# A change to a kernel

A Trainium2 kernel in Tile. Each change is traced through the code before it is run; then its result is given, and at the end why.

## The inputs

From the reference program:

~~~python
D_MODEL = 1024
BATCH = 1
SEQ = 256
DEPTH = 4
N_MIXERS = 3
EPS = 1e-6
N_GLA = (DEPTH + 2) // 3
N_SGU = (DEPTH + 1) // 3
N_FOX = DEPTH // 3
GLA_HEADS = 4
GLA_DK = D_MODEL // (2 * GLA_HEADS)
GLA_DV = D_MODEL // GLA_HEADS
GLA_KD = GLA_HEADS * GLA_DK
GLA_VD = GLA_HEADS * GLA_DV
GLA_RANK = 16
GLA_NORMALIZER = 16.0
GLA_CHUNK = 64
GLA_IN = 2 * GLA_KD + 2 * GLA_VD + GLA_RANK
SGU_WIDTH = D_MODEL
SGU_GROUPS = 4
SGU_GDIM = SGU_WIDTH // SGU_GROUPS
SGU_CHUNK = 128
SGU_IN = 3 * SGU_WIDTH
FOX_HEADS = 16
FOX_DH = 64
FOX_AD = FOX_HEADS * FOX_DH
FOX_BLOCK = 128
FOX_IN = 4 * FOX_AD + FOX_HEADS
FORGET_BIAS_INIT = 2.0
DEPTH_2 = 1
D_CONV = D_MODEL
CONV_WIDTH = 3
HEAD_DIM = 64
HEADS_PER_GROUP = 8
DILATED_GROUPS = ((128, 1), (512, 4), (2048, 16))
N_ATTN_HEADS = HEADS_PER_GROUP * len(DILATED_GROUPS)
D_ATTN = N_ATTN_HEADS * HEAD_DIM
D_ATTN_OUT = HEADS_PER_GROUP * HEAD_DIM
BLOCK = 128
ROT_DIM = HEAD_DIM // 4
ROPE_THETA = 500000.0
PEER_HEADS = 8
def setup_inputs(seed=0):
    out = dict(first_inputs(seed))
    for name, value in second_inputs(seed + 1).items():
        if name != "x":
            out[name + "_2"] = value
    return out
def setup_inputs(seed=0):
    import zlib
    import numpy as np
    out = dict(_drawn_inputs(seed))
    spreads = {}
    factors = {'fox_b_f': 2.865,
     'norm_mix_2': 15.166,
     'gate_bias_2': 33.517,
     'norm_ffn_2': 112.72,
     'final_norm_2': 185.467,
     'peer_w_query_2': 2.916,
     'peer_sub_keys_2': 2.883,
     'peer_down_2': 3.521,
     'peer_up_2': 2.864,
     'w_attn_out_2': 4.625}
    for name, (base, spread) in spreads.items():
        noise = np.random.default_rng([zlib.crc32(name.encode()), seed]).standard_normal(out[name].shape)
        drawn = base * np.exp(spread * noise) if base else spread * noise
        out[name] = __import__('jax').numpy.asarray(drawn.astype(out[name].dtype))
    for name, factor in factors.items():
        out[name] = (out[name] * factor).astype(out[name].dtype)
    return out
~~~

## The kernel

This version passes the check below. Parts that the changes do not touch are left out, as marked.

~~~python
import math
from contextlib import ExitStack
import numpy as np
import concourse.bass as bass
from concourse import mybir
F32 = mybir.dt.float32
F32R = mybir.dt.float32r
I32 = mybir.dt.int32
U32 = mybir.dt.uint32
AF = mybir.ActivationFunctionType
ALU = mybir.AluOpType
AX = mybir.AxisListType
P = 128
S = 256
D = 1024
KT = D // P
NTB = S // P
EPS = 1e-6
NEG = -1.0e30
CH = 1024
RAW = 4
HIGH = 6
LEAD = 5
# ... lines 24 to 29 stand in the diff
COLS = {}
def _layout():
    o = 0
    for name, n in [("g_pre", 32), ("g_post", 32), ("b_mod", 96), ("c", 8), ("b_a", 8),
                    ("g_head", 16), ("gate_bias", 16), ("conv_w", 24), ("norm_mix", 8),
                    ("norm_ffn", 8), ("g_q", 1), ("g_k", 1), ("b_f", 1)]:
        COLS[name] = o
        o += n
    return o
NCOLS = _layout()
def build(nc, tc, I, out, dbg=None):
    with ExitStack() as ctx:
        ctx.enter_context(tc.manual_schedule())
# ... lines 43 to 54 stand in the diff
    tt = nc.vector.tensor_tensor
    ts = nc.vector.tensor_scalar
    stt = nc.vector.scalar_tensor_tensor
    mm = nc.tensor.matmul
    def pj():
        return ps_j.tile([P, 512], F32, tag="pj", name="pj")
    def pm():
        return ps_m.tile([P, 512], F32, tag="pm", name="pm")
    def flat(ap):
        return ap.rearrange("p a b -> p (a b)")
    tasks, later = [], []
    def add(gen, to=tasks):
        to.append(gen)
    def tick():
        for g in list(tasks):
            try:
                next(g)
            except StopIteration:
                tasks.remove(g)
        tick_later()
    def drain():
        while tasks:
            tick()
    def tick_later():
        for g in list(later):
            try:
                next(g)
            except StopIteration:
                later.remove(g)
        return bool(later)
# ... lines 85 to 96 stand in the diff
        nc.gpsimd.memset(r, 0.0)
    rows_i = [0]
    def col(name, i=0, n=1):
        o = COLS[name] + i
        return cols[:, o:o + n]
    sc = const.tile([P, KT], F32, name="sc")
    act(sc, col("c", 0, 8), AF.Silu)
    LN_EXP, EXP_TANH, SILU_SIN = "natural_log_exp_and_others", "exp_and_others", "silu_and_others"
    warm = nc.scalar.preload_act_table_set
    warm(LN_EXP)
    plan = []
    def plan_fm(t, n, nk=KT):
        plan.extend((t[c], nk) for c in range(n))
    def plan_tm(t, n):
        plan.extend((t[g, c], 2) for g in range(n) for c in range(4))
    for l in range(4):
        if l in (0, 3):
            j = l // 3
            plan_tm(I["gla_v"][j], 2)
            plan_fm(I["gla_qk"][j], 8)
            plan_fm(I["gla_z"][j], 8)
            plan_fm(I["gla_out"][j], 8)
        elif l == 1:
            plan_tm(I["sgu_v"], 2)
            plan_fm(I["sgu_uz"], 16)
            plan_fm(I["sgu_out"], 8)
        else:
            plan_tm(I["fox_qkv"], 6)
            plan_fm(I["fox_z"], 8)
            plan_fm(I["fox_out"], 8)
    plan_tm(I["hyb_qkv"], 9)
    plan_fm(I["hyb_fm"], 40)
    plan_fm(I["hyb_conv"], 8)
    plan_fm(I["hyb_attn"], 4, 4)
    plan_fm(I["hyb_out"], 8)
    first_query = len(plan)
    plan_fm(I["w_query"], 16)
    raw, parts = {}, {}
    nxt_w = [0]
    def w_load(i):
        if i < len(plan):
            raw[i] = wpool.tile([P, CH], F32, tag="wr", name="wr")
            nc.sync.dma_start(raw[i], plan[i][0])
    def w_split(i):
        if i >= len(plan):
            return
        w = raw.pop(i)
        wh = spool.tile([P, CH], F32R, tag="wh", name="wh")
        wl = spool.tile([P, CH], F32R, tag="wl", name="wl")
        act(wh, w, AF.Copy)
        c = POOL_COLS if i < first_query else 0
        if c:
            nc.gpsimd.tensor_tensor(wl[:, 0:c], w[:, 0:c], wh[:, 0:c].bitcast(F32), op=ALU.subtract)
        tt(wl[:, c:], w[:, c:], wh[:, c:].bitcast(F32), op=ALU.subtract)
        a = plan[i][1]
        parts[i] = (wh.rearrange("p (a b) -> p a b", a=a), wl.rearrange("p (a b) -> p a b", a=a))
        w_load(i + RAW)
    held = []
    def w_next(hold=False):
        i = nxt_w[0]
        nxt_w[0] += 1
        if hold:
            held.append(i + LEAD)
        else:
            w_split(i + LEAD)
        return parts.pop(i)
    def w_late():
        while held:
            w_split(held.pop(0))
    mods = {}
    mctx = ExitStack()
    mpool = mctx.enter_context(tc.tile_pool(name="mpool", bufs=3))
# ... lines 169 to 175 left out
    def m_load(i):
        if i < len(mchunks):
            l, part, kt = mchunks[i]
            if i < MFIRST and i % 2:
                mraw[i] = wpool.tile([P, D], F32, tag="wr", name="wm")
            else:
                mraw[i] = mpool.tile([P, D], F32, tag="wmod", name="wmod")
            nc.sync.dma_start(mraw[i], I["w_mod"][l, part, kt])
    def m_step():
# ... lines 185 to 189 left out
        w = mraw.pop(i)
        if kt == 0:
            mods[l, part, "acc"] = mpool.tile([P, D], F32, tag="macc", name="macc", bufs=2)
        acc = mods[l, part, "acc"]
        if i >= MFIRST:
            m_load(i + 2)
        if kt == 0:
            ts(acc, w, sc[:, 0:1], None, op0=ALU.mult)
        else:
            stt(acc, w, sc[:, kt:kt + 1], acc, op0=ALU.mult, op1=ALU.add)
        if kt == KT - 1:
            add(m_cols(l, part), later)
    def m_cols(l, part):
        acc = mods.pop((l, part, "acc"))
        mc = tiny.tile([P, 8], F32, tag=f"modc{part}", name="modc", bufs=2)
        mods[l, part] = mc
        for _ in range(0 if part == SHIFT else 3):
            yield
        p = pm()
        for g in range(2):
            mm(p[32 * g:32 * g + 32, :], ones[:, 0:32], acc[:, g * 512:(g + 1) * 512], start=True, stop=True)
        yield
        R = next_rows()
        act(R[0:64], p[0:64], AF.Copy)
        yield
        pc = pm()
        pcv = pc.rearrange("p (t g) -> p t g", g=P)
        for t in range(4):
            nc.tensor.transpose(pcv[:, t, 0:64], R[0:64, t * P:(t + 1) * P], ident[0:64, 0:64])
        tt(mc.rearrange("p (g t) -> p t g", t=4), pc.rearrange("p (t g r) -> p t g r", g=4, r=32)[:, :, 0:2, 0],
           col("b_mod", l * 24 + part * 8, 8).rearrange("p (g t) -> p t g", t=4), op=ALU.add)
        if part == SCALE:
            stt(mc, mc, 1.0, col("g_pre", l * 8, 8), op0=ALU.add, op1=ALU.mult)
        elif part == GATE:
            tt(mc, mc, col("g_post", l * 8, 8), op=ALU.mult)
    def mod_steps(per_tick):
        for n in per_tick:
            for _ in range(n):
# ... lines 228 to 232 left out
    def rsqrt(ss, n, scale, tag):
        v = tiny.tile([P, n], F32, tag=f"rv{tag}", name="rv")
        ts(v, ss, scale, EPS, op0=ALU.mult, op1=ALU.add)
        return power(v, n, tag)
    def power(v, n, tag):
        r = tiny.tile([P, n], F32, tag=f"rr{tag}", name="rr")
        nc.gpsimd.tensor_tensor(r, v, mhalf[:, 0:n], op=ALU.pow)
        return r
    def rowsum(p, g, sq, first, last):
        mm(p[32 * g:32 * g + 32, 0:S], ones[:, 0:32], sq, start=first, stop=last)
    def rows_to_cols(p, n):
        h = 32 * n
        R = next_rows()
        act(R[0:h, 0:S], p[0:h, 0:S], AF.Copy)
        pc = pm()
        pcv = pc[:, 0:2 * P].rearrange("p (t g) -> p t g", g=P)
        for tb in range(NTB):
            nc.tensor.transpose(pcv[:, tb, 0:h], R[0:h, tb * P:(tb + 1) * P], ident[0:h, 0:h])
        return pcv
    def bcast_rows(p, o, c0, c1):
        for tb, c in ((0, c0), (1, c1)):
            nc.tensor.transpose(p[:, o + tb * P:o + (tb + 1) * P], c.to_broadcast([P, P]), ident)
    def split(src, H, L):
        act(H, src, AF.Copy)
        tt(L, src, H.bitcast(F32), op=ALU.subtract)
    def new_h(full):
        h = npool.tile([P, KT, S], F32, tag="h", name="h") if full else None
        return h, npool.tile([P, KT, S], F32R, tag="hH", name="hH"), npool.tile([P, KT, S], F32R, tag="hL", name="hL")
    def make_h(rb, A, B, hs, before=None):
        h, hH, hL = hs
# ... lines 263 to 293 left out
    def proj_fm(n, H, L, consume, nk=KT, per_block=False, hold=False):
        nb = KT // nk
        for b in range(n * nb):
            if b % nb == 0:
                wh, wl = w_next(hold=hold and b == n * nb - 1)
# ... lines 299 to 312 left out
    def proj_tm(n, H, L, consume):
        for gi in range(n):
            ps = [pj() for _ in range(NTB)]
            for c in range(4):
                wh, wl = w_next()
# ... lines 318 to 355 left out
        tt(a, a, r1, op=ALU.mult)
        ms = tiny.tile([P, 2], F32, tag="s0", name="s0")
        tt(ms, a, s0[0], op=ALU.add)
# ... lines 359 to 375 left out
    def log_sigmoid(dst, raw_, bias, lp, shape, np_=P):
# ... lines 377 to 379 left out
        act(t1, t1, AF.Exp, scale=-1.0)
# ... lines 381 to 383 left out
        act(t1, t1, AF.Ln, bias=one_c[:np_])
        yield
        tt(dst, dst, t1, op=ALU.subtract)
    def gated(o, oH, oL, hH, hL, zt, ready, tanh=False):
        zs = {}
        def gate():
            last = None
            for b in range(KT):
# ... lines 392 to 397 left out
                last = b
# ... lines 399 to 410 left out
        proj_fm(8, hH, hL, c_z, per_block=True)
    def gla(l, hs, lp, nA, nB, nF):
        j = l // 3
        h, hH, hL = hs
# ... lines 415 to 433 left out
        def decay():
# ... lines 435 to 443 left out
            raws = []
            for hp in range(2):
                pl = pm()
                for m in range(2):
                    hd = hp * 2 + m
# ... lines 449 to 477 left out
        def c_q(c, p):
            stt(flat(q[:, 2 * c:2 * c + 2]), p, float(P) ** -0.5, flat(eq[0][:, 2 * c:2 * c + 2]),
                op0=ALU.mult, op1=ALU.mult)
# ... lines 481 to 503 left out
        def outs(hd):
# ... lines 505 to 507 left out
            for d in range(2):
                f0 = hd * 256 + d * P
                po = p[:, d * S:(d + 1) * S]
# ... lines 511 to 518 left out
        def mix():
# ... lines 520 to 538 left out
            for hp in range(2):
                rb = pm()
                for m in range(2):
                    hd = 2 * hp + m
# ... lines 543 to 552 left out
        gated(o, oH, oL, hH, hL, lp.tile([P, KT, S], F32, name="zt"), ready)
        drain()
        return out_proj(oH, oL, lp.tile([P, KT, S], F32, tag="v", name="pr"), l, nA, nB, nF)
    def sgu(l, hs, lp, nA, nB, nF):
        h, hH, hL = hs
# ... lines 558 to 574 left out
        def ln():
# ... lines 576 to 579 left out
            for tb in range(NTB):
                ts(v[:, tb], v[:, tb], nm[:, tb:tb + 1], None, op0=ALU.add)
                jk = lp.tile([P, D], F32, tag="jk", name="jk")
# ... lines 583 to 611 left out
        gated(u, oH, oL, hH, hL, lp.tile([P, KT, S], F32, name="zt"), ready)
        drain()
        return out_proj(oH, oL, lp.tile([P, KT, S], F32, tag="v", name="pr"), l, nA, nB, nF)
    def transpose_blocks(src, dst, nblk, scale, done=None):
# ... lines 616 to 631 left out
    def fox(l, hs, lp, nA, nB, nF):
        h, hH, hL = hs
# ... lines 634 to 682 left out
        def pair(blk):
            ps = [pm(), pm()]
# ... lines 685 to 692 left out
            for e in range(2):
# ... lines 694 to 700 left out
                for i, (_, o0, n) in enumerate(SP):
                    act(pr[:, o0:o0 + n], pr[:, o0:o0 + n], AF.Exp, scale=0.125, bias=st[:, 2 + i:3 + i],
                        accum_out=st[:, 4 + i:5 + i])
# ... lines 704 to 723 left out
            po = pm()
            for kb, o0, n in ((0, 0, S), (1, P, P)):
                for e in range(2):
                    hd = 2 * blk + e
# ... lines 728 to 741 left out
        gated(o, oH, oL, hH, hL, npool.tile([P, KT, S], F32, tag="h", name="zt"), ready, tanh=True)
        drain()
        return out_proj(oH, oL, lp.tile([P, KT, S], F32, tag="qkT", name="pr"), l, nA, nB, nF)
    def hybrid(hs):
        h, hH, hL = hs
        with tc.tile_pool(name="hyb", bufs=1) as lp:
# ... lines 748 to 775 left out
            def rotary(half):
                for tb in range(NTB):
# ... lines 778 to 782 left out
                    tt(w1[:, 0], t1, cs, op=ALU.mult)
                    tt(w1[:, 1], t2, sn, op=ALU.mult)
                    tt(w1[:, 2], t2, cs, op=ALU.mult)
                    tt(w1[:, 3], t1, sn, op=ALU.mult)
                    tt(t1, w1[:, 0], w1[:, 1], op=ALU.subtract)
                    tt(t2, w1[:, 2], w1[:, 3], op=ALU.add)
                    yield
                yield from transpose_blocks(qk[:, :, half * 1536:(half + 1) * 1536],
                                            qkT[:, 12 * half:12 * half + 12], 12, None)
            def mask():
                for _ in range(8):
                    yield
                nc.scalar.dma_start(msk, I["hyb_mask"])
            add(mask())
            add(angles())
            proj_tm(3, hH, hL, c_qk)
            add(rotary(0))
            proj_tm(3, hH, hL, lambda g, tb, p: c_qk(g + 3, tb, p))
# ... lines 801 to 803 left out
            proj_tm(3, hH, hL, c_v)
            aHL = npool.tile([P, 2, 4, S], F32R, tag="h", name="aHL")
            aH, aL = aHL[:, 0], aHL[:, 1]
            QB = ((0, 384), (384, 768))
            def pair(blk):
                prt = lp.tile([P, 2, 1152], F32, tag="prh", name="prh", bufs=2)
                prs = [prt[:, 0], prt[:, 1]]
                st = tiny.tile([P, 2, 2, 4], F32, tag="sth", name="sth")
                for g in range(3):
                    b = g * 4 + blk
                    ps = [pm(), pm()]
                    for o0, q0, n in ((0, 0, P), (P, P, S)):
                        for e in range(2):
                            rs = slice(e * 64, e * 64 + 64)
                            mm(ps[e][:, o0:o0 + n], qkT[rs, b, q0:q0 + P], qkT[rs, 12 + b, 0:n], start=True, stop=True)
                    for e in range(2):
                        for i, (o0, n, d0) in enumerate(((0, P, g * P), (P, S, 384 + g * S))):
                            nc.vector.tensor_tensor_reduce(out=prs[e][:, d0:d0 + n], in0=ps[e][:, o0:o0 + n],
                                                           in1=msk[:, d0:d0 + n], scale=1.0, scalar=-3.0e38,
                                                           op0=ALU.add, op1=ALU.max, accum_out=st[:, e, i, g:g + 1])
                    yield
                mx = tiny.tile([P, 2, 2], F32, tag="mxh", name="mxh")
                ls = tiny.tile([P, 2, 2], F32, tag="lsh", name="lsh")
                nc.vector.tensor_reduce(mx, st[:, :, :, 0:3], axis=AX.X, op=ALU.max)
                ts(mx, mx, -0.125, None, op0=ALU.mult)
                for e in range(2):
                    for i, (o0, n) in enumerate(QB):
                        act(prs[e][:, o0:o0 + n], prs[e][:, o0:o0 + n], AF.Exp, scale=0.125, bias=mx[:, e, i:i + 1],
                            accum_out=ls[:, e, i:i + 1])
                yield
                nc.vector.reciprocal(ls, ls)
                for e in range(2):
                    for i, (o0, n) in enumerate(QB):
                        ts(prs[e][:, o0:o0 + n], prs[e][:, o0:o0 + n], ls[:, e, i:i + 1], None, op0=ALU.mult)
                yield
                po = pm()
                def pv(g, pT):
                    for kb, o0, n in ((0, 0, S), (1, P, P)):
                        for e in range(2):
                            hd = g * 8 + 2 * blk + e
                            mm(po[e * 64:(e + 1) * 64, o0:o0 + n], v[:, kb, hd * 64:(hd + 1) * 64],
                               pT[e][:, kb * S:kb * S + n], start=(g == 0 and kb == 0), stop=(g == 2 and kb == 1))
                last = None
                for g in range(3):
                    pT = []
                    for e in range(2):
                        pt = pm()
                        nc.tensor.transpose(pt[:, 0:P], prs[e][:, g * P:(g + 1) * P], ident)
                        for kb in range(2):
                            o0 = 384 + g * S + kb * P
                            nc.tensor.transpose(pt[:, (1 + kb) * P:(2 + kb) * P], prs[e][:, o0:o0 + P], ident)
                        t = lp.tile([P, 384], F32, tag="pT", name="pT", bufs=4)
                        if e:
                            act(t, pt[:, 0:384], AF.Copy)
                        else:
                            nc.vector.tensor_copy(t, pt[:, 0:384])
                        pT.append(t)
                    if last is not None:
                        pv(g - 1, last)
                    last = pT
                    yield
                pv(2, last)
                split(po[:, 0:S], aH[:, blk], aL[:, blk])
# ... lines 867 to 870 left out
            def c_c(c, p):
                act(bcx[:, 2 * c:2 * c + 2], p.rearrange("p (a b) -> p a b", a=2), AF.Copy)
            def c_x(c, p):
                tt(z[:, 2 * c:2 * c + 2, 2:2 + S], bcx[:, 2 * c:2 * c + 2],
                   p.rearrange("p (a b) -> p a b", a=2), op=ALU.mult)
            def conv():
                for i in range(KT):
                    d = bcx[:, i]
                    ts(d, z[:, i, 0:S], col("conv_w", i), None, op0=ALU.mult)
                    stt(d, z[:, i, 1:S + 1], col("conv_w", 8 + i), d, op0=ALU.mult, op1=ALU.add)
                    stt(d, z[:, i, 2:S + 2], col("conv_w", 16 + i), d, op0=ALU.mult, op1=ALU.add)
                    if i % 2:
                        yield
            def pairs():
                for blk in range(4):
                    add(pair(blk))
                    for _ in range(5):
                        yield
            add(pairs())
            proj_fm(8, hH, hL, c_c)
            proj_fm(8, hH, hL, c_x)
            add(conv())
            gt = [None]
            def c_g(c, p):
                if c == 0:
                    gt[0] = lp.tile([P, 16, S], F32, tag="big24b", name="gt")
                for m in range(2):
                    i = 2 * c + m
                    act(gt[0][:, i], p[:, m * S:(m + 1) * S], AF.Sigmoid, bias=col("gate_bias", i))
            yt = {}
            def c_b(c, p):
                sl = slice(2 * c, 2 * c + 2)
                tt(bcx[:, sl], bcx[:, sl], p.rearrange("p (a b) -> p a b", a=2), op=ALU.mult)
            def y_split():
                yt["H"] = lp.tile([P, KT, S], F32R, tag="v", name="yH")
                yt["L"] = lp.tile([P, KT, S], F32R, tag="prh", name="yL", bufs=2)
                for c in range(4):
                    sl = slice(2 * c, 2 * c + 2)
                    split(bcx[:, sl], yt["H"][:, sl], yt["L"][:, sl])
                    yield
            proj_fm(8, hH, hL, c_b)
            drain()
            add(y_split())
            proj_fm(16, hH, hL, c_g)
            def c_yc(c, p):
                d = flat(gt[0][:, 2 * c:2 * c + 2])
                tt(d, d, p, op=ALU.mult)
            gH = npool.tile([P, KT, S], F32R, tag="hH", name="gH")
            gL = npool.tile([P, KT, S], F32R, tag="hL", name="gL")
            def c_ya(c, p):
                d = flat(gt[0][:, 8 + 2 * c:10 + 2 * c])
                e = flat(gt[0][:, 2 * c:2 * c + 2])
                tt(d, d, p, op=ALU.mult)
                tt(e, e, d, op=ALU.add)
                split(e, flat(gH[:, 2 * c:2 * c + 2]), flat(gL[:, 2 * c:2 * c + 2]))
            proj_fm(8, yt["H"], yt["L"], c_yc)
            proj_fm(4, aH, aL, c_ya, nk=4)
            pss = pm()
            def sums(i, sq):
                yield
                rowsum(pss, 0, sq[:, 0], i == 0, i == KT - 1)
            def c_o(i, p):
                tt(xT[:, i], xT[:, i], p, op=ALU.add)
                sq = work.tile([P, 3, S], F32, tag="sq", name="sq", bufs=2)
                act(sq[:, 0], xT[:, i], AF.Square)
                add(sums(i, sq))
            proj_fm(8, gH, gL, c_o, per_block=True)
            drain()
            st = rows_to_cols(pss, 1)
            r = rsqrt(st[:, :, 0], 2, 1.0 / D, "b")
            rb = pm()
            bcast_rows(rb, 0, r[:, 0:1], r[:, 1:2])
            hs2 = new_h(True)
            make_h(rb[:, 0:S], col("norm_ffn", 0, 8), None, hs2)
# ... lines 945 to 1096 stand in the diff
        m_load(i)
        if i == 3:
            nc.sync.dma_start(ident, I["ident"])
            nc.sync.dma_start(xT, I["x"])
            nc.sync.dma_start(tri, I["tri"])
    hs = new_h(True)
    h, hH, hL = hs
    def start():
        pss = pm()
        for kt in range(KT):
            sq = work.tile([P, 3, S], F32, tag="sq", name="sq", bufs=2)
            act(sq[:, 0], xT[:, kt], AF.Square)
            rowsum(pss, 0, sq[:, 0], kt == 0, kt == KT - 1)
        yield
        st = rows_to_cols(pss, 1)
        s0[0] = tiny.tile([P, 2], F32, tag="s0", name="s0")
        ts(s0[0], st[:, :, 0], 1.0 / D, EPS, op0=ALU.mult, op1=ALU.add)
        r0 = power(s0[0], 2, "b")
        yield
        rb0 = pm()
        bcast_rows(rb0, 0, r0[:, 0:1], r0[:, 1:2])
        while nxt_m[0] < MFIRST:
            yield
        for kt in range(KT):
            stt(h[:, kt], xT[:, kt], mods[0, SCALE][:, kt:kt + 1], rb0[:, 0:S], op0=ALU.mult, op1=ALU.mult)
# ... lines 1122 to 1135 left out
    while tick_later():
        pass
    B0 = mods[0, SHIFT]
    for kt in range(KT):
        act(hH[:, kt], h[:, kt], AF.Identity, bias=B0[:, kt:kt + 1])
        stt(hL[:, kt], h[:, kt], B0[:, kt:kt + 1], hH[:, kt].bitcast(F32), op0=ALU.add, op1=ALU.subtract)
        if kt in (2, 5):
            w_split(1 + kt // 2)
    for kt in range(KT):
        act(h[:, kt], h[:, kt], AF.Identity, bias=B0[:, kt:kt + 1])
    for c in range(4, LEAD):
        w_split(c)
    for l in range(4):
# ... lines 1149 to 1152 left out
        with tc.tile_pool(name=f"L{l}", bufs=1) as lp:
            hs = (gla, sgu, fox, gla)[l](l, hs, lp, nA, nB, l in (1, 2))
        if dbg == l:
            dump()
            mctx.close()
            return
    mctx.close()
# ... lines 1160 to 1163 left out
    peer(hs)
def layouts(inp):
    g = {k: np.asarray(v) for k, v in inp.items()}
    f32 = np.float32
    def colv(v):
        return v.reshape(-1, P).T
    def fm(w, nk=KT):
        k, n = w.shape
        c = CH // nk
        return np.ascontiguousarray(w.reshape(nk, P, n // c, c).transpose(2, 1, 0, 3).reshape(n // c, P, CH))
    def tm(w):
        k, n = w.shape
        return np.ascontiguousarray(w.reshape(4, 2, P, n // 512, 512).transpose(3, 0, 2, 1, 4).reshape(n // 512, 4, P, CH))
    d = {}
    cols = np.zeros((P, NCOLS), f32)
    def put(name, a):
        cols[:, COLS[name]:COLS[name] + a.shape[1]] = a
# ... lines 1181 to 1190 left out
    put("g_q", np.concatenate([g["fox_g_q"][0]] * 2)[:, None])
    put("g_k", np.concatenate([g["fox_g_k"][0]] * 2)[:, None])
    cols[:16, COLS["b_f"]] = g["fox_b_f"][0]
    d["cols"] = cols
    d["x"] = np.ascontiguousarray(g["x"].reshape(S, KT, P).transpose(2, 1, 0))
    d["ident"] = np.eye(P, dtype=f32)
    t = np.arange(P)
    lo = (t[None, :] >= t[:, None]).astype(f32)
    d["tri"] = np.concatenate([lo, np.ones((P, P), f32), lo], axis=1)
    cz = np.where(t[:, None] >= t[None, :], 0.0, NEG).astype(f32)
    d["fox_mask"] = np.concatenate([cz, np.zeros((P, P), f32), cz], axis=1)
    i = np.arange(S)[:, None]
    jj = np.arange(S)[None, :]
    hm = []
    for win, dil in ((128, 1), (512, 4), (2048, 16)):
        ok = (i >= jj) & ((i - jj) % dil == 0) & (i - jj <= win)
        hm.append(np.where(ok, 0.0, NEG).astype(f32))
    d["hyb_mask"] = np.ascontiguousarray(np.concatenate([m[:P, :P] for m in hm] + [m[P:] for m in hm], axis=1))
    d["w_mod"] = np.ascontiguousarray(g["w_mod"].reshape(4, KT, P, 3, D).transpose(0, 3, 1, 2, 4))
    wi = g["gla_w_in"]
    d["gla_qk"] = np.stack([fm(w[:, 0:1024]) for w in wi])
    d["gla_z"] = np.stack([fm(w[:, 2048:3072]) for w in wi])
    d["gla_v"] = np.stack([tm(w[:, 1024:2048]) for w in wi])
    al = np.zeros((2, P, KT, 32), f32)
    al[..., :16] = wi[:, :, 3072:].reshape(2, KT, P, 16).transpose(0, 2, 1, 3)
    d["gla_al"] = al
    a2 = np.zeros((2, 4, 32, 512), f32)
    a2[:, :, :16] = g["gla_w_a2"][:, None]
    d["gla_a2"] = a2.reshape(2, P, 512)
    d["gla_out"] = np.stack([fm(w) for w in g["gla_w_out"]])
    w = g["sgu_w_in"][0]
    d["sgu_uz"] = fm(np.concatenate([w[:, 0:1024], w[:, 2048:3072]], axis=1))
    d["sgu_v"] = tm(w[:, 1024:2048])
    d["sgu_ws"] = np.ascontiguousarray(g["sgu_w_s"][0].transpose(2, 0, 1))
    d["sgu_bs"] = np.ascontiguousarray(g["sgu_b_s"])
    d["sgu_lng"] = np.ascontiguousarray(g["sgu_ln_g"][0])
    d["sgu_lnb"] = np.ascontiguousarray(g["sgu_ln_b"][0])
    d["sgu_out"] = fm(g["sgu_w_out"][0])
    w = g["fox_w_in"][0]
    d["fox_qkv"] = tm(w[:, 0:3072])
    d["fox_z"] = fm(w[:, 3072:4096])
    d["fox_f"] = np.ascontiguousarray(w[:, 4096:].reshape(KT, P, 16).transpose(1, 0, 2))
    d["fox_out"] = fm(g["fox_w_out"][0])
    d["pos"] = np.ascontiguousarray(g["positions_2"].reshape(NTB, P).T)
    half = 8
    d["inv_freq"] = (500000.0 ** (-np.arange(half, dtype=np.float32) * (2.0 / 16))).astype(f32)
    w = g["w_in_2"][0]
    d["hyb_qkv"] = tm(w[:, 3072:3072 + 4608])
    d["hyb_fm"] = fm(np.concatenate([w[:, 1024:2048], w[:, 2048:3072], w[:, 0:1024], w[:, 7680:]], axis=1))
    d["hyb_conv"] = fm(g["w_conv_out_2"][0])
    d["hyb_attn"] = fm(g["w_attn_out_2"][0], nk=4)
    d["hyb_out"] = fm(g["w_out_2"][0])
    d["w_query"] = fm(g["peer_w_query_2"][0])
    d["sub_keys"] = np.ascontiguousarray(g["peer_sub_keys_2"][0].reshape(16, P, P).transpose(2, 0, 1))
# ... lines 1245 to 1251 stand in the diff
    import concourse.tile as _tile
    from concourse.bass_utils import run_bass_kernel_spmd as _run
    nc = _bacc.Bacc("TRN2", target_bir_lowering=False, num_devices=1)
    arrays = layouts(inputs)
    I = {k: nc.dram_tensor(f"in_{k}", a.shape, mybir.dt.from_np(a.dtype), kind="ExternalInput").ap()
         for k, a in arrays.items()}
    out = nc.dram_tensor("out_0", (S, D), F32, kind="ExternalOutput").ap()
    with _tile.TileContext(nc) as tc:
        build(nc, tc, I, out)
    r = _run(nc, [{f"in_{k}": a for k, a in arrays.items()}], core_ids=[0])
    return r.results[0]["out_0"].reshape(1, S, D)
~~~

## The check

Each version is built for the chip and then run in the instruction-level simulator with its race detector on. The run must end, and the outputs must be finite and agree with the reference within bounds. A version can fail by a data race, a semaphore race, a deadlock, NaN or inf, wrong values, a read of memory that it has not written, or a refusal by the build. The simulator fills memory that was never written with NaN and refuses most reads of bytes that still belong to an earlier tile. Tile gives a tile its slot at its first write; tiles of one tag take their slots in the order in which the code first writes them, while other ready work may be reordered; a deadlock over slots is found when the kernel is built.

## Change 1, to the kernel above

~~~diff
--- before.py
+++ after.py
@@ -24,6 +24,9 @@
 PJ = 3
 POOL_COLS = 768
 ROWS = 6
+S4 = 6
+UP_POOL = 512
+DENSE = (6, 6)
 BIG = 12582912.0
 PI32 = 3.1415925
 TWO_PI = (6.28125, 0.0019350051879882812, 3.019916050561733e-07)
@@ -43,12 +46,14 @@
         _build(ctx, nc, tc, I, out, dbg)
 def _build(ctx, nc, tc, I, out, dbg):
     PS = bass.MemoryType.PSUM
-    const = ctx.enter_context(tc.tile_pool(name="const", bufs=1))
-    wpool = ctx.enter_context(tc.tile_pool(name="wpool", bufs=RAW))
-    spool = ctx.enter_context(tc.tile_pool(name="spool", bufs=HIGH))
-    npool = ctx.enter_context(tc.tile_pool(name="npool", bufs=1))
-    work = ctx.enter_context(tc.tile_pool(name="work", bufs=2))
+    keep = ctx.enter_context(tc.tile_pool(name="keep", bufs=1))
     tiny = ctx.enter_context(tc.tile_pool(name="tiny", bufs=4))
+    wctx = ctx.enter_context(ExitStack())
+    const = wctx.enter_context(tc.tile_pool(name="const", bufs=1))
+    wpool = wctx.enter_context(tc.tile_pool(name="wpool", bufs=RAW))
+    spool = wctx.enter_context(tc.tile_pool(name="spool", bufs=HIGH))
+    npool = wctx.enter_context(tc.tile_pool(name="npool", bufs=1))
+    work = wctx.enter_context(tc.tile_pool(name="work", bufs=2))
     ps_j = ctx.enter_context(tc.tile_pool(name="ps_j", bufs=PJ, space=PS))
     ps_m = ctx.enter_context(tc.tile_pool(name="ps_m", bufs=8 - PJ, space=PS))
     act = nc.scalar.activation
@@ -85,12 +90,12 @@
     cols = const.tile([P, NCOLS], F32, name="cols")
     nc.sync.dma_start(cols, I["cols"])
     xT = const.tile([P, KT, S], F32, name="xT")
-    ident = const.tile([P, P], F32, name="ident")
+    ident = keep.tile([P, P], F32, name="ident")
     tri = const.tile([P, 384], F32, name="tri")
     ones = const.tile([P, 256], F32, name="ones")
     nc.vector.memset(ones, 1.0)
     one_c = ones[:, 0:1]
-    mhalf = const.tile([P, 16], F32, name="mhalf")
+    mhalf = keep.tile([P, 16], F32, name="mhalf")
     nc.vector.memset(mhalf, -0.5)
     rows2 = [const.tile([P, 512], F32, name=f"rows{i}") for i in range(2)]
     for r in rows2:
@@ -945,152 +950,274 @@
             return hs2
     def peer(hs):
         h, hH, hL = hs
-        with tc.tile_pool(name="peer", bufs=1) as lp, tc.tile_pool(name="rows", bufs=ROWS) as rows, \
-                tc.tile_pool(name="rt", bufs=2) as rt:
-            skT = lp.tile([P, 16, P], F32, name="skT")
-            nc.sync.dma_start(skT, I["sub_keys"])
-            io16 = lp.tile([P, 16], F32, name="io16")
-            nc.sync.dma_start(io16, I["iota16"].partition_broadcast(P))
-            fn = lp.tile([P, D], F32, name="fn")
-            nc.sync.dma_start(fn, I["final_norm"].partition_broadcast(P))
-            u = lp.tile([P, NTB, D], F32, name="u_tm")
-            xt = lp.tile([P, NTB, D], F32, name="x_tm")
-            def to_tm(src, dst):
-                for tb in range(NTB):
-                    for g in range(2):
-                        p = pm()
-                        for m in range(4):
-                            nc.tensor.transpose(p[:, m * P:(m + 1) * P],
-                                                src[:, g * 4 + m, tb * P:(tb + 1) * P], ident)
-                        act(dst[:, tb, g * 512:(g + 1) * 512], p, AF.Copy)
-            s_all = lp.tile([P, 8, NTB, 256], F32, name="s_all")
-            def c_q(hd, p):
-                q = rt.tile([P, 512], F32, tag="q", name="q")
-                act(q, p, AF.Copy)
-                ps = pm()
-                for tb in range(NTB):
-                    for c in range(2):
-                        o = tb * 256 + c * P
-                        mm(ps[:, o:o + P], q[:, c * S + tb * P:c * S + (tb + 1) * P], skT[:, hd * 2 + c],
-                           start=True, stop=True)
-                act(flat(s_all[:, hd]), ps, AF.Copy)
-            def route(tb, hd, res):
-                v = rt.tile([P, 2, 16], F32, tag="v", name="v")
-                ix = rt.tile([P, 2, 16], U32, tag="ix", name="ix")
-                fi = rt.tile([P, 2, 16], F32, tag="fi", name="fi")
-                scr = rt.tile([P, 256], F32, tag="scr", name="scr")
+        with ExitStack() as pctx:
+            _peer(pctx, h, hH, hL)
+    def _peer(pctx, h, hH, hL):
+        lp = pctx.enter_context(tc.tile_pool(name="peer", bufs=1, side="right"))
+        rows = pctx.enter_context(tc.tile_pool(name="rows", bufs=ROWS, side="right"))
+        rctx = pctx.enter_context(ExitStack())
+        rt = rctx.enter_context(tc.tile_pool(name="rt", bufs=2, side="right"))
+        skT = rt.tile([P, 16, P], F32, name="skT", bufs=1)
+        nc.sync.dma_start(skT, I["sub_keys"])
+        iota = lp.tile([P, P], F32, name="iota")
+        nc.sync.dma_start(iota, I["iota"].partition_broadcast(P))
+        u = lp.tile([P, NTB, D], F32, name="u_tm")
+        y = lp.tile([P, NTB, D], F32, name="y")
+        def to_tm(src, dst):
+            for tb in range(NTB):
+                for g in range(2):
+                    p = pm()
+                    for m in range(4):
+                        nc.tensor.transpose(p[:, m * P:(m + 1) * P],
+                                            src[:, g * 4 + m, tb * P:(tb + 1) * P], ident)
+                    act(dst[:, tb, g * 512:(g + 1) * 512], p, AF.Copy)
+        s_all = rt.tile([P, 8, NTB, 256], F32, name="s_all", bufs=1)
+        def c_q(hd, p):
+            q = rt.tile([P, 512], F32, tag="q", name="q")
+            act(q, p, AF.Copy)
+            ps = pm()
+            for tb in range(NTB):
                 for c in range(2):
-                    yield from top16(s_all[:, hd, tb, c * P:(c + 1) * P], v[:, c], ix[:, c], scr[:, c * P:(c + 1) * P])
-                nc.vector.tensor_copy(fi, ix)
-                cand = rt.tile([P, 16, 16], F32, tag="cand", name="cand")
-                tt(cand, v[:, 0, :, None].to_broadcast([P, 16, 16]), v[:, 1:2, :].to_broadcast([P, 16, 16]), op=ALU.add)
+                    o = tb * 256 + c * P
+                    mm(ps[:, o:o + P], q[:, c * S + tb * P:c * S + (tb + 1) * P], skT[:, hd * 2 + c],
+                       start=True, stop=True)
+            act(flat(s_all[:, hd]), ps, AF.Copy)
+        ij_tm = [lp.tile([P, 2, P], F32, name=f"ij{tb}") for tb in range(NTB)]
+        w_tm = [lp.tile([P, P], F32, name=f"w{tb}") for tb in range(NTB)]
+        def route(tb, hd, res):
+            v = rt.tile([P, 2, 16], F32, tag="v", name="v")
+            ix = rt.tile([P, 2, 16], U32, tag="ix", name="ix")
+            fi = rt.tile([P, 2, 16], F32, tag="fi", name="fi")
+            scr = rt.tile([P, 256], F32, tag="scr", name="scr")
+            for c in range(2):
+                yield from top16(s_all[:, hd, tb, c * P:(c + 1) * P], v[:, c], ix[:, c], scr[:, c * P:(c + 1) * P])
+            nc.vector.tensor_copy(fi, ix)
+            cand = rt.tile([P, 16, 16], F32, tag="cand", name="cand")
+            tt(cand, v[:, 0, :, None].to_broadcast([P, 16, 16]), v[:, 1:2, :].to_broadcast([P, 16, 16]), op=ALU.add)
+            yield
+            bv = rt.tile([P, 16], F32, tag="bv", name="bv")
+            bp = rt.tile([P, 16], U32, tag="bp", name="bp")
+            yield from top16(flat(cand), bv, bp, scr)
+            ab = rt.tile([P, 2, 16], U32, tag="ab", name="ab")
+            ts(ab[:, 0], bp, 4, None, op0=ALU.logical_shift_right)
+            ts(ab[:, 1], bp, 15, None, op0=ALU.bitwise_and)
+            abf = rt.tile([P, 2, 16], F32, tag="abf", name="abf")
+            nc.vector.tensor_copy(abf, ab)
+            yield
+            if hd < DENSE[tb]:
+                ij = ij_tm[tb][:, :, hd * 16:(hd + 1) * 16]
+            else:
+                ij = rt.tile([P, 2, 16], F32, tag="ij", name="ij")
+            for c in range(2):
+                sel = rt.tile([P, 16, 16], F32, tag="cand", name="sel")
+                tt(sel, abf[:, c, :, None].to_broadcast([P, 16, 16]),
+                   iota[:, None, 0:16].to_broadcast([P, 16, 16]), op=ALU.is_equal)
+                tt(sel, sel, fi[:, c:c + 1, :].to_broadcast([P, 16, 16]), op=ALU.mult)
+                nc.vector.tensor_reduce(ij[:, c], sel, axis=AX.X, op=ALU.add)
                 yield
-                bv = rt.tile([P, 16], F32, tag="bv", name="bv")
-                bp = rt.tile([P, 16], U32, tag="bp", name="bp")
-                yield from top16(flat(cand), bv, bp, scr)
-                ab = rt.tile([P, 2, 16], U32, tag="ab", name="ab")
-                ts(ab[:, 0], bp, 4, None, op0=ALU.logical_shift_right)
-                ts(ab[:, 1], bp, 15, None, op0=ALU.bitwise_and)
-                abf = rt.tile([P, 2, 16], F32, tag="abf", name="abf")
-                nc.vector.tensor_copy(abf, ab)
+            idx = lp.tile([P, 16], I32, tag="idx", name="idx", bufs=6)
+            stt(idx, ij[:, 0], 128.0, ij[:, 1], op0=ALU.mult, op1=ALU.add)
+            nb = rt.tile([P, 2], F32, tag="nb", name="nb")
+            ts(nb[:, 0:1], bv[:, 0:1], -1.0, None, op0=ALU.mult)
+            g = lp.tile([P, 16], F32, tag="g", name="g", bufs=6)
+            act(g, bv, AF.Exp, bias=nb[:, 0:1], accum_out=nb[:, 1:2])
+            yield
+            nc.vector.reciprocal(nb[:, 1:2], nb[:, 1:2])
+            ts(g, g, nb[:, 1:2], None, op0=ALU.mult)
+            res.extend((idx, g))
+        def top16(vals, v, ix, scr):
+            nc.vector.max(v[:, 0:8], vals)
+            nc.vector.max_index(ix[:, 0:8], v[:, 0:8], vals)
+            yield
+            nc.vector.match_replace(scr, v[:, 0:8], vals, -3.0e38)
+            nc.vector.max(v[:, 8:16], scr)
+            nc.vector.max_index(ix[:, 8:16], v[:, 8:16], scr)
+            yield
+        def gather(table, idx, s):
+            t = rows.tile([P, D], F32, tag="row", name="row")
+            nc.gpsimd.indirect_dma_start(out=t, out_offset=None, in_=I[table],
+                                         in_offset=bass.IndirectOffsetOnAxis(ap=idx[:, s:s + 1], axis=0))
+            return t
+        def down(tb, idx, a, s):
+            t = gather("down", idx, s)
+            stt(t, t, 1.0, u[:, tb], op0=ALU.mult, op1=ALU.mult, accum_out=a[:, s:s + 1])
+        def up(tb, idx, w, s):
+            t = gather("up", idx, s)
+            stt(y[:, tb], t, w[:, s:s + 1], y[:, tb], op0=ALU.mult, op1=ALU.add)
+        def transposed(src, n, name):
+            k = src.shape[-1]
+            p = pj()
+            nc.tensor.transpose(p[0:k, 0:P], src, ident)
+            d = lp.tile([P, P], F32, tag=name, name=name, bufs=n)
+            act(d[0:k], p[0:k, 0:P], AF.Copy)
+            return d
+        def spread(tb, W, ijT, wT):
+            K = DENSE[tb] * 16
+            for g in range(P // 8):
+                EJ = s4.tile([P, 8, P], F32, tag="s4", name="EJ")
+                nc.gpsimd.tensor_tensor(EJ[0:K], iota[0:K, None, :].to_broadcast([K, 8, P]),
+                                        ijT[1][0:K, g * 8:g * 8 + 8, None].to_broadcast([K, 8, P]), op=ALU.subtract)
+                act(EJ[0:K], EJ[0:K], AF.Square)
+                act(EJ[0:K], EJ[0:K], AF.Relu, scale=-1.0, bias=1.0)
+                EI = s4.tile([P, 8, P], F32, tag="s4", name="EI")
                 yield
-                sel = rt.tile([P, 16, 16], F32, tag="cand", name="sel")
-                ij = rt.tile([P, 2, 16], F32, tag="ij", name="ij")
-                for c in range(2):
-                    tt(sel, abf[:, c, :, None].to_broadcast([P, 16, 16]),
-                       io16[:, None, :].to_broadcast([P, 16, 16]), op=ALU.is_equal)
-                    tt(sel, sel, fi[:, c:c + 1, :].to_broadcast([P, 16, 16]), op=ALU.mult)
-                    nc.vector.tensor_reduce(ij[:, c], sel, axis=AX.X, op=ALU.add)
-                    yield
-                idx = rt.tile([P, 16], I32, tag="idx", name="idx", bufs=4)
-                stt(idx, ij[:, 0], 128.0, ij[:, 1], op0=ALU.mult, op1=ALU.add)
-                nb = rt.tile([P, 2], F32, tag="nb", name="nb")
-                ts(nb[:, 0:1], bv[:, 0:1], -1.0, None, op0=ALU.mult)
-                g = rt.tile([P, 16], F32, tag="g", name="g", bufs=4)
-                act(g, bv, AF.Exp, bias=nb[:, 0:1], accum_out=nb[:, 1:2])
-                yield
-                nc.vector.reciprocal(nb[:, 1:2], nb[:, 1:2])
-                ts(g, g, nb[:, 1:2], None, op0=ALU.mult)
-                res.extend((idx, g))
-            def top16(vals, v, ix, scr):
-                nc.vector.max(v[:, 0:8], vals)
-                nc.vector.max_index(ix[:, 0:8], v[:, 0:8], vals)
-                yield
-                nc.vector.match_replace(scr, v[:, 0:8], vals, -3.0e38)
-                nc.vector.max(v[:, 8:16], scr)
-                nc.vector.max_index(ix[:, 8:16], v[:, 8:16], scr)
-                yield
-            def gather(table, idx, s):
-                t = rows.tile([P, D], F32, tag="row", name="row")
-                nc.gpsimd.indirect_dma_start(out=t, out_offset=None, in_=I[table],
-                                             in_offset=bass.IndirectOffsetOnAxis(ap=idx[:, s:s + 1], axis=0))
-                return t
-            def down(tb, idx, a, s):
-                t = gather("down", idx, s)
-                jk = rt.tile([P, D], F32, tag="jk", name="jk", bufs=1)
-                stt(jk, t, 1.0, u[:, tb], op0=ALU.mult, op1=ALU.mult, accum_out=a[:, s:s + 1])
-            def up(po, idx, w, s, first, last):
-                t = gather("up", idx, s)
-                dg = rt.tile([P, P], F32, tag="dg", name="dg", bufs=3)
-                act(dg, ident, AF.Copy, scale=w[:, s:s + 1])
-                for n in range(2):
-                    mm(po[n], dg, t[:, n * 512:(n + 1) * 512], start=first, stop=last)
-            def finish(tb, po):
-                y = lp.tile([P, D], F32, tag="y", name="y")
-                jk = rt.tile([P, D], F32, tag="jk", name="jk", bufs=1)
-                ssv = tiny.tile([P, 1], F32, tag="ssv", name="ssv")
-                for n in range(2):
-                    tt(y[:, n * 512:(n + 1) * 512], po[n], xt[:, tb, n * 512:(n + 1) * 512], op=ALU.add)
-                act(jk, y, AF.Square, accum_out=ssv)
-                r = rsqrt(ssv, 1, 1.0 / D, "f")
-                stt(y, y, r[:, 0:1], fn, op0=ALU.mult, op1=ALU.mult)
-                nc.sync.dma_start(out[tb * P:(tb + 1) * P, :], y)
-            units = [(tb, hd) for tb in range(NTB) for hd in range(8)]
-            routed = {}
-            acc = {}
-            def q_head(hd):
+                for k in range(8):
+                    t = g * 8 + k
+                    ts(EI[0:K, k], iota[0:K], ijT[0][0:K, t:t + 1], wT[0:K, t:t + 1], op0=ALU.is_equal, op1=ALU.mult)
+                    if k % 2:
+                        yield
+                for k in range(0, 8, 4):
+                    p = pj()
+                    for m in range(4):
+                        mm(p[:, m * P:(m + 1) * P], EJ[0:K, k + m], EI[0:K, k + m], start=True, stop=True)
+                    act(flat(W[:, g * 8 + k:g * 8 + k + 4]), p, AF.Copy)
+                    yield
+        unitsA = [(tb, hd) for tb in range(NTB) for hd in range(DENSE[tb])]
+        unitsB = [(tb, hd) for tb in range(NTB) for hd in range(DENSE[tb], 8)]
+        units = unitsA + unitsB
+        routed = {}
+        heads = [0]
+        def q_head():
+            hd = heads[0]
+            if hd < 8:
+                heads[0] += 1
                 proj_fm(2, hH, hL, lambda c, p: c_q(hd, p))
-            q_head(0)
-            to_tm(h, u)
-            routed[0] = []
-            for _ in route(*units[0], routed[0]):
-                pass
+        q_head()
+        to_tm(h, u)
+        routed[0] = []
+        for _ in route(*units[0], routed[0]):
+            pass
+        to_route = [1]
+        def routes(ahead):
+            while to_route[0] < len(units):
+                i = to_route[0]
+                to_route[0] += 1
+                while units[i][1] >= heads[0] or i > now[0] + 4:
+                    yield
+                res = []
+                yield from route(*units[i], res)
+                routed[i] = res
+        now = [0]
+        router = routes(1)
+        side = []
+        def turn():
+            for g in list(side):
+                if next(g, True):
+                    side.remove(g)
+        W, ijT, wT = [None] * NTB, [None] * NTB, [None] * NTB
+        def weight(i, a, w):
+            act(w, a, AF.Gelu)
+            tt(w, w, routed[i][1], op=ALU.mult)
+        for i, (tb, hd) in enumerate(unitsA):
+            now[0] = i
+            if i < 7:
+                q_head()
+            if i == 0:
+                to_tm(xT, y)
+            if i == DENSE[0] - 1:
+                q_head()
+            if i == DENSE[0]:
+                wctx.close()
+                s4 = pctx.enter_context(tc.tile_pool(name="s4", bufs=S4))
+                W[0] = pctx.enter_context(tc.tile_pool(name="W0", bufs=1)).tile([P, P, P], F32, name="W0")
+                ijT[0] = [transposed(ij_tm[0][:, c, 0:DENSE[0] * 16], 2, f"ijT{c}") for c in range(2)]
+                wT[0] = transposed(w_tm[0][:, 0:DENSE[0] * 16], 2, "wT")
+                side.append(spread(0, W[0], ijT[0], wT[0]))
+            while i not in routed:
+                next(router)
+            idx, g = routed[i]
+            a = lp.tile([P, 16], F32, tag="a", name="a", bufs=2)
+            for s in range(16):
+                down(tb, idx, a, s)
+                if s >= 2:
+                    next(router, None)
+                turn()
+            weight(i, a, w_tm[tb][:, hd * 16:(hd + 1) * 16])
+        for _ in router:
+            pass
+        while side:
+            turn()
+        rctx.close()
+        W[1] = pctx.enter_context(tc.tile_pool(name="W1", bufs=1)).tile([P, P, P], F32, name="W1")
+        ijT[1] = [transposed(ij_tm[1][:, c, 0:DENSE[1] * 16], 2, f"ijT{c}") for c in range(2)]
+        wT[1] = transposed(w_tm[1][:, 0:DENSE[1] * 16], 2, "wT")
+        def tail():
             pend = None
-            for i in range(len(units) + 1):
-                if i + 1 < 8:
-                    q_head(i + 1)
-                if i == 0:
-                    to_tm(xT, xt)
-                nxt = None
+            for i in range(len(unitsA), len(units) + 1):
                 if i < len(units):
                     tb, hd = units[i]
-                    idx, g = routed.pop(i)
-                    a = rt.tile([P, 16], F32, tag="a", name="a")
-                if i + 1 < len(units):
-                    routed[i + 1] = []
-                    nxt = route(*units[i + 1], routed[i + 1])
-                if pend is not None:
-                    (ptb, phd), pidx, pw = pend
-                    if phd == 0:
-                        acc[ptb] = [pm(), pm()]
+                    idx, g = routed[i]
+                    a = lp.tile([P, 16], F32, tag="a", name="a", bufs=2)
                 for s in range(16):
                     if i < len(units):
                         down(tb, idx, a, s)
+                        yield
                     if pend is not None:
-                        up(acc[ptb], pidx, pw, s, phd == 0 and s == 0, phd == 7 and s == 15)
-                    if nxt is not None and s >= 2:
-                        next(nxt, None)
-                if nxt is not None:
-                    for _ in nxt:
-                        pass
-                if pend is not None and phd == 7:
-                    finish(ptb, acc[ptb])
+                        up(*pend, s)
+                        yield
                 pend = None
                 if i < len(units):
-                    w = rt.tile([P, 16], F32, tag="w", name="w", bufs=3)
-                    act(w, a, AF.Gelu)
-                    tt(w, w, g, op=ALU.mult)
-                    pend = (units[i], idx, w)
+                    w = lp.tile([P, 16], F32, tag="wu", name="wu", bufs=2)
+                    weight(i, a, w)
+                    pend = (tb, idx, w)
+        rest = tail()
+        spreading = spread(1, W[1], ijT[1], wT[1])
+        raws = {}
+        def raw_load(i):
+            if i < P:
+                raws[i] = rows.tile([P, D], F32, tag="row", name="raw")
+                nc.sync.dma_start(raws[i], I["up"][i * P:(i + 1) * P, :])
+        def up_split(i):
+            if i >= P:
+                return
+            t = raws.pop(i)
+            uh = s4.tile([P, D], F32R, tag="s4", name="uh")
+            ul = s4.tile([P, D], F32R, tag="s4", name="ul")
+            act(uh, t, AF.Copy)
+            c = UP_POOL
+            nc.gpsimd.tensor_tensor(ul[:, 0:c], t[:, 0:c], uh[:, 0:c].bitcast(F32), op=ALU.subtract)
+            tt(ul[:, c:], t[:, c:], uh[:, c:].bitcast(F32), op=ALU.subtract)
+            wh = lp.tile([P, S], F32R, tag="wh", name="wh", bufs=2)
+            wl = lp.tile([P, S], F32R, tag="wl", name="wl", bufs=2)
+            for tb in range(NTB):
+                sl = slice(tb * P, (tb + 1) * P)
+                act(wh[:, sl], W[tb][:, :, i], AF.Copy)
+                tt(wl[:, sl], W[tb][:, :, i], wh[:, sl].bitcast(F32), op=ALU.subtract)
+            upp[i] = (uh, ul, wh, wl)
+        upp = {}
+        n = 0
+        for _ in spreading:
+            n += 1
+            if n % 6 == 0:
+                next(rest, None)
+        for i in range(2):
+            raw_load(i)
+        up_split(0)
+        acc = [[pm() for _ in range(2)] for _ in range(NTB)]
+        for i in range(P):
+            raw_load(i + 2)
+            up_split(i + 1)
+            uh, ul, wh, wl = upp.pop(i)
+            for tb in range(NTB):
+                for lw, ru in ((wh, uh), (wh, ul), (wl, uh)):
+                    for m in range(2):
+                        mm(acc[tb][m], lw[:, tb * P:(tb + 1) * P], ru[:, m * 512:(m + 1) * 512],
+                           start=(i == 0 and lw is wh and ru is uh), stop=(i == P - 1 and lw is wl))
+            next(rest, None)
+        for _ in rest:
+            pass
+        fn = rows.tile([P, D], F32, tag="row", name="fn")
+        nc.sync.dma_start(fn, I["final_norm"].partition_broadcast(P))
+        for tb in range(NTB):
+            for m in range(2):
+                yv = y[:, tb, m * 512:(m + 1) * 512]
+                tt(yv, acc[tb][m], yv, op=ALU.add)
+            jk = rows.tile([P, D], F32, tag="row", name="jk")
+            ssv = tiny.tile([P, 1], F32, tag="ssv", name="ssv")
+            act(jk, y[:, tb], AF.Square, accum_out=ssv)
+            r = rsqrt(ssv, 1, 1.0 / D, "f")
+            stt(y[:, tb], y[:, tb], r[:, 0:1], fn, op0=ALU.mult, op1=ALU.mult)
+            nc.sync.dma_start(out[tb * P:(tb + 1) * P, :], y[:, tb])
     def dump():
         nc.sync.dma_start(out, xT)
     for i in range(6):
@@ -1245,7 +1372,7 @@
     d["down"] = np.ascontiguousarray(g["peer_down_2"][0])
     d["up"] = np.ascontiguousarray(g["peer_up_2"][0])
     d["final_norm"] = np.ascontiguousarray(g["final_norm_2"])
-    d["iota16"] = np.arange(16, dtype=f32)
+    d["iota"] = np.arange(P, dtype=f32)
     return d
 def kernel(**inputs):
     import concourse.bacc as _bacc
~~~

### Trace

1. The diff, in order.
   - Constants `S4 = 6`, `UP_POOL = 512`, `DENSE = (6, 6)`.
   - Pools: new `keep`; `tiny` moves ahead; `const`, `wpool`, `spool`, `npool`, `work` go under `wctx`.
   - `ident` and `mhalf` move to `keep`.
   - `peer` becomes `_peer`: pools `peer`, `rows`, `rt` on `side="right"`, `rt` under `rctx`. `skT` and `s_all` move to `rt`; `io16` becomes `iota` [P,128]; `xt` becomes `y`.
   - Six heads per token block go dense: `spread` builds `W[tb]` [128,128,128] through `s4` and `pj`. The loop over `P` streams table `up` into four `pm` banks. Four units stay on gathers in `tail`.
   - The input `iota16` becomes `iota`.

2. Does `wctx.close()` at i=6 free anything still needed? One `q_head()` runs before the loop (head 0), then i=0..5 give heads 1..6, and `if i == DENSE[0] - 1` gives head 7 at i=5. At i=6 `hd < 8` is false. Eight heads of two chunks take all 16 `w_query` entries, so `hH`, `hL`, `wh`, `wl` have had their last read. `xT` is last read by `to_tm(xT, y)` at i=0, and `h` by `to_tm(h, u)`. Later code uses `ident` and `mhalf`, both in `keep`; `ones`, `cols` and `rows2` do not occur after it. Nothing is stranded.

3. Pool order. Left: `keep`, `tiny`, then the `wctx` pools, with `mctx` and the layer pools closed before `peer(hs)`. Closing `wctx` peels the left top, and `s4`, `W0` take it. Right: `rt` is the innermost and `rctx.close()` comes after `for _ in router: pass` and `while side: turn()`. Both sides are last-in, first-out.

4. Space during routing. Old peer pools: 49,216 for the single tiles, 24,576 for rows, about 16 KB for `rt`: near 90 KB. New: `peer` 28,160, rows 24,576, `rt` near 34.5 KB: about 87 KB. The left side is unchanged in sum, so this phase shrinks.

5. Space with `W1`, in bytes. `peer`: iota 512, u 8,192, y 8,192, ij 2,048, w 1,024, idx 384, g 384, ijT0 and ijT1 2,048, wT 1,024, a 128, wu 128, wh 2,048, wl 2,048 = 28,160. Rows 24,576, `s4` 6×4,096 = 24,576, W 2×65,536 = 131,072, `keep` 576. Sum 208,960. The Trainium skill gives about 208 KiB usable per partition after the descriptor scratch, leaving about 3,900 bytes for `tiny`. Its printed tags (modc, rv, rr, s0, ssv, sth, mxh, lsh) cost about 1.5 KB even with each slot rounded up to 32 bytes. Some tags are in left-out lines, so the total cannot be formed. This stays a risk without a printed line that breaks it.

6. Router slots. `idx` and `g` have `bufs=6`, and the generator stops at `i > now[0] + 4`. At now=0 units 0..4 can be live, five of six; at now=6, units 6..10. After the loop now is 11 and the last unit is 15 = 11+4, so the bare `for _ in router` ends. `while i not in routed` at i=1 meets heads=3 and unit (0,1), so it advances. Units 12..15 then hold four slots through `tail`.

7. Does `cand` (two slots) jam now that both `sel` tiles use its tag? cand takes one slot, sel0 the other, and sel1 follows cand, whose last read in the second `top16` precedes it in code. The next cand follows sel0, reduced already. It clears.

8. Before the first `spread`: at i=6, units 0..5 have been routed and `weight` has filled `w_tm[0][:, 0:96]`; `ij_tm[0]` likewise. `transposed` takes a [128,96] source, `ident` [128,128], output `p[0:96, 0:128]`, and copies `d[0:k]`. Every later read is `[0:K]` with K=96, so the unwritten rows 96..127 are never read. tb=1 uses units 6..11, finished before `ijT[1]`.

9. `spread` by hand, g=0. GpSimd writes EJ from `iota` minus a column, SBUF only. Square, then `Relu` with scale −1 and bias 1, gives 1 at equality and 0 at integer distances. EI is `is_equal` times the weight, with two fp32 pointer scalars. `mm(p[:, m*P:...], EJ, EI)` contracts 96 rows and fills 128 rows by 128 columns, four tokens to one 512-column bank, each with its own start. Clearing the bank's bits by a later start leaves the finished columns' data, and nothing accumulates on them. g=7 writes tokens 56..63 and g=15 tokens 120..127, so all of W is written. W is [j, token, i].

10. Orientation: `idx` is ij0·128 + ij1. `raws[i]` loads rows i·128..i·128+127, so its partition is ij1 = j. `W[tb][:, :, i]` is [j, token], the proper stationary operand. The result is [token, 512]. The high/low split sends hi·hi, hi·lo and lo·hi, the scheme already used by the projections.

11. Accumulation. `acc` takes four of five `pm` banks. After that neither `rest` nor `up_split` asks for `pm`, and `spread` on `pj` has ended. Start is at i=0 with `lw is wh and ru is uh`, once per bank; stop at i=127 in the last pair. Each group has its own bank, so no start clears another group's bits.

12. Slots in the dense loop. At i=0: raws 0 and 1 loaded, split 0 done; then raw 2, split 1, matmuls of 0. `s4` holds two pairs, four of six. `wh` and `wl` hold i and i+1, two of two; split i+2 is written after the matmuls of i. Row tiles: raw i+2 and raw i+1, plus at most one gather that is used at once. i=64 is the same; at i=126 `raw_load(128)` returns, and at 127 `up_split(128)` returns. No instruction waits for a later one in code.

13. `rest`: unit 12 yields 16 times, 13..15 yield 32 each, the last pass 16, 128 in total. `spreading` yields 7×16 = 112 times and advances it 18 times; the loop covers the remainder. `pend` keeps its own `idx` and a `wu` slot from two. `routed[i][1]` is never popped.

14. Neighbours and finish. `down` now writes over its gathered row in place, same-index elementwise, then frees it. GpSimd interleaves gathers with subtracts, with Tile supplying the waits. `y` starts as x, receives the `up` terms of units 12..15, and gets `acc` after `rest` is exhausted. `fn` and two `jk` use three row slots. PSUM reads are by DVE and ScalarE only, one PSUM input each.

15. Weighing. No race, cycle, stale read or wrong index was found. The riskiest new access is the left pools over the former weight buffers; the head count that reaches 8 at i=5, before `wctx.close()`, closes it. What remains open is the margin of about 3,900 bytes for `tiny`, which would show as a build refusal. A pass is the likelier outcome.

Verdict before the run: it passes the check (chance of passing: 77 in 100).

### Result

The version passed the check.

## Why change 1 passed

A near version read memory that it had not written, or went out of bounds:

~~~text
RuntimeError: Attempt to read data for sbuf tensor s_all_9393 (id: 1176) accessed memory that's potentially conflicting with
  - bz_6944 (line 872, 
~~~

From that version to this one:

~~~diff
--- before.py
+++ after.py
@@ -1093,7 +1093,10 @@
                 i = to_route[0]
                 to_route[0] += 1
+                while units[i][1] >= heads[0] or i > now[0] + 4:
+                    yield
                 res = []
                 yield from route(*units[i], res)
                 routed[i] = res
+        now = [0]
         router = routes(1)
         side = []
@@ -1107,4 +1110,5 @@
             tt(w, w, routed[i][1], op=ALU.mult)
         for i, (tb, hd) in enumerate(unitsA):
+            now[0] = i
             if i < 7:
                 q_head()
~~~

The riskiest place is the router, which but for its guard would now run ahead of the projections that fill `s_all`. Only `c_q`, called from `q_head()`, writes `s_all[:, hd]`, while `route` reads it first in `top16`.

At i=0 two heads are written: one by the `q_head()` before the loop and one by the call in it, so `heads[0]` is 2. The loop then calls `next(router, None)` 14 times (s=2..15). One `route` yields 11 times (2+2 in the first two `top16` calls, 1, 2, 1, 2, 1), so the 12th call finishes unit 1 and takes up unit 2, which is head 2. Here `while units[i][1] >= heads[0] ...: yield` holds it, as 2 >= 2, until i=1 has run `q_head()`.

The near version lacks that line. Its 12th call issues `nc.vector.max` on head 2's scores before any write to them in the code. Tile orders accesses as the code writes them, so the later write cannot serve this read. That fits the message: a read of `s_all` met bytes that may still be those of `bz`, a tile from a left-out line. The message names both tiles but not the reading instruction; unit 2 as the first offender is likely, from the count.

The rule, a write in program order before the first read, comes from the code and the message.

On a chip. No chip run of this version is shown, and a pass in the simulator leaves that open.

The trace in hindsight. The forecast was right, but no step closed the risk that the near version shows. Step 6 came closest: it used the guard mainly for the six `idx` and `g` slots and did not ask whether `s_all[:, hd]` is written before `route` reads it.

Step 6 is also false in "at i=1 meets heads=3 and unit (0,1), so it advances": unit 1 finishes at the 12th router call of i=0, with `heads[0]` at 2, so at i=1 `while i not in routed` does not run. Its "At now=0 units 0..4 can be live" is too wide as well: with `heads[0]` at 2 the guard lets in only units 0 and 1, so the six slots still suffice. The other counts hold: 208,960 bytes, about 3,900 left, 112, 18 and 128 yields.

The pass settles step 5's doubt, which rested on unseen `tiny` tags: the build found space.

To carry over. When a generator is allowed to run ahead over several units, count its yields against the calls per turn, and check that the line producing each unit's input has run in program order before the generator takes up that unit.
